# A change to a kernel

A Trainium2 kernel in raw Bass. Each change is traced through the code before it is run; then its result is given, and at the end why.

## The inputs

From the reference program:

~~~python
D_MODEL = 1024
BATCH = 1
SEQ = 512
DEPTH = 2
N_MEM = 256
N_HEADS = 4
HEAD_DIM = 64
BRANCH_W = N_HEADS * HEAD_DIM
N_BRANCH = 5
ROPE_THETA = 500000.0
ROT_64 = 16
ROT_32 = 8
Q_BLOCK = 128
IDX_HEADS = 8
IDX_DIM = 32
TOPK_MAX = 256
MOBA_BLOCK = 256
MOBA_TOPK = 3
MOBA_Q_CHUNK = 64
DIFF_DIM = 32
Q_LORA = 256
KV_LORA = 128
MLA_NOPE = 64
MLA_ROPE = 32
MLA_V = 64
DN_ALPHA = (2 * DEPTH) ** 0.25
DN_BETA = (8 * DEPTH) ** -0.25
LN_EPS = 1e-5
RMS_EPS = 1e-6
IN_LAYOUT = (
    ("a_q", BRANCH_W), ("a_k", BRANCH_W), ("a_v", BRANCH_W),
    ("i_q", IDX_HEADS * IDX_DIM), ("i_k", IDX_DIM), ("i_w", IDX_HEADS),
    ("b_q", BRANCH_W), ("b_k", BRANCH_W), ("b_v", BRANCH_W),
    ("c_q", BRANCH_W), ("c_k", BRANCH_W), ("c_v", BRANCH_W),
    ("d_cq", Q_LORA), ("d_ckv", KV_LORA), ("d_kr", MLA_ROPE),
    ("e_q", BRANCH_W),
    ("z", N_BRANCH * BRANCH_W),
    ("g", N_BRANCH * D_MODEL),
)
IN_WIDTH = sum(s for _, s in IN_LAYOUT)
def setup_inputs(seed: int = 0) -> dict:
    key = jax.random.key(seed)
    ks = jax.random.split(key, 16)
    f32 = jnp.float32
    def nrm(k, shape, scale):
        return jax.random.normal(k, shape, f32) * scale
    return {
        "x": nrm(ks[0], (BATCH, SEQ, D_MODEL), 1.0),
        "mem": nrm(ks[1], (BATCH, N_MEM, D_MODEL), 1.0),
        "ln0_g": 1.0 + nrm(ks[2], (D_MODEL,), 0.02),
        "ln0_b": nrm(ks[3], (D_MODEL,), 0.02),
        "w_in": nrm(ks[4], (DEPTH, D_MODEL, IN_WIDTH), D_MODEL ** -0.5),
        "mla_q_norm": 1.0 + nrm(ks[5], (DEPTH, Q_LORA), 0.02),
        "w_uq": nrm(ks[6], (DEPTH, Q_LORA, N_HEADS * (MLA_NOPE + MLA_ROPE)), Q_LORA ** -0.5),
        "mla_kv_norm": 1.0 + nrm(ks[7], (DEPTH, KV_LORA), 0.02),
        "w_ukv": nrm(ks[8], (DEPTH, KV_LORA, N_HEADS * (MLA_NOPE + MLA_V)), KV_LORA ** -0.5),
        "diff_lam": nrm(ks[9], (DEPTH, 4, DIFF_DIM), 0.1),
        "diff_norm": 1.0 + nrm(ks[10], (DEPTH, 2 * DIFF_DIM), 0.02),
        "w_mem_kv": nrm(ks[11], (DEPTH, D_MODEL, 2 * BRANCH_W), D_MODEL ** -0.5),
        "w_branch": nrm(ks[12], (DEPTH, N_BRANCH, BRANCH_W, D_MODEL), BRANCH_W ** -0.5 * DN_BETA),
        "w_out": nrm(ks[13], (DEPTH, D_MODEL, D_MODEL), D_MODEL ** -0.5 * DN_BETA),
        "ln_g": 1.0 + nrm(ks[14], (DEPTH, D_MODEL), 0.02),
        "ln_b": nrm(ks[15], (DEPTH, D_MODEL), 0.02),
    }
def setup_inputs(seed=0):
    import zlib
    import numpy as np
    out = dict(_drawn_inputs(seed))
    spreads = {}
    factors = {'mem': 7.104,
     'ln0_g': 2.775,
     'ln0_b': 2.668,
     'mla_q_norm': 8.0,
     'w_uq': 5.112,
     'mla_kv_norm': 8.0,
     'w_ukv': 3.924,
     'diff_lam': 8.0,
     'diff_norm': 8.0,
     'w_mem_kv': 6.735}
    for name, (base, spread) in spreads.items():
        noise = np.random.default_rng([zlib.crc32(name.encode()), seed]).standard_normal(out[name].shape)
        drawn = base * np.exp(spread * noise) if base else spread * noise
        out[name] = __import__('jax').numpy.asarray(drawn.astype(out[name].dtype))
    for name, factor in factors.items():
        out[name] = (out[name] * factor).astype(out[name].dtype)
    return out
~~~

## The kernel

This version passes the check below. Parts that the changes do not touch are left out, as marked.

~~~python
from contextlib import ExitStack
import numpy as np
import concourse.bass as bass
from concourse import mybir
F32 = mybir.dt.float32
F32R = mybir.dt.float32r
ALU = mybir.AluOpType
ACT = mybir.ActivationFunctionType
AX = mybir.AxisListType
P = 128
D = 1024
T = 512
DEPTH = 2
NT = T // P
KD = D // P
MEM = 256
NH = 4
HD = 64
BW = NH * HD
N_BRANCH = 5
IH, ID = 8, 32
TOPK = min(256, T // 4)
ROUNDS = TOPK // 8
QL, KVL = 256, 128
MR = 32
ROPE_THETA = 500000.0
ALPHA = (2 * DEPTH) ** 0.25
LN_EPS = 1e-5
RMS_EPS = 1e-6
MASKED = -1.0e30
TAKEN = -3.0e38
NAMES = [("a_q", BW), ("a_k", BW), ("a_v", BW), ("i_q", IH * ID), ("i_k", ID), ("i_w", IH),
         ("b_q", BW), ("b_k", BW), ("b_v", BW), ("c_q", BW), ("c_k", BW), ("c_v", BW),
         ("d_cq", QL), ("d_ckv", KVL), ("d_kr", MR), ("e_q", BW), ("z", N_BRANCH * BW), ("g", N_BRANCH * D)]
OFF = {}
_at = 0
for _n, _w in NAMES:
    OFF[_n] = _at
    _at += _w
IN_WIDTH = _at
BRANCH = {b: i for i, b in enumerate("ABCDE")}
SCALE = {"A": HD ** -0.5, "B": HD ** -0.5, "C": (HD // 2) ** -0.5, "D": (HD + MR) ** -0.5, "E": HD ** -0.5}
UNITS = NT * NH
CHUNKS = {
    "E": [(OFF["e_q"], BW), (OFF["z"] + 4 * BW, BW)],
    "IX": [(OFF["i_q"], IH * ID + ID + IH)],
    "A1": [(OFF["a_v"], BW), (OFF["z"], BW)], "A0": [(OFF["a_q"], 2 * BW)],
    "B1": [(OFF["b_v"], BW), (OFF["z"] + BW, BW)], "B0": [(OFF["b_q"], 2 * BW)],
    "C1": [(OFF["c_v"], BW), (OFF["z"] + 2 * BW, BW)], "C0": [(OFF["c_q"], 2 * BW)],
    "D0": [(OFF["d_cq"], QL + KVL + MR)], "D1": [(OFF["z"] + 3 * BW, BW)],
}
for _b in "ABCDE":
    for _c in range(2):
        CHUNKS[f"g{_b}{_c}"] = [(OFF["g"] + BRANCH[_b] * D + _c * 512, 512)]
WIDTH = {c: sum(w for _, w in r) for c, r in CHUNKS.items()}
WIDTH["O0"] = WIDTH["O1"] = 512
WIDTH["DU"] = 640
ORDER = ["IX", "E", "A1", "A0", "B1", "B0", "gE0", "gE1", "gB0", "gB1", "C0", "C1", "gA0", "gA1",
         "D0", "D1", "DU", "gC0", "gC1", "gD0", "gD1", "O0", "O1"]
LAG_T, LAG_V = 2, 3
def prep_steps(b, j):
    if b == "D":
        return [("qt", b, j), ("ev", b, j)]
    return ([("qt", b, j // 2)] if j % 2 == 0 else []) + [("ev", b, j)]
def att_steps(b):
    out = [] if b == "E" else [[x] for j in range(2) for x in prep_steps(b, j)]
    for i in range(UNITS + LAG_V):
        out.append([("V", b, i - LAG_V)] if i >= LAG_V else [])
        if 0 <= i - LAG_T < UNITS:
            out[-1].append(("T", b, i - LAG_T))
        out.append([("S", b, i)] if i < UNITS else [])
        if b != "E" and i in (4, 8):
            out[-1] += prep_steps(b, 1 + i // 4)
    return out
def diff_steps():
    out = [[x] for j in range(2) for x in prep_steps("C", j)]
    for i in range(UNITS + 5):
        first, second, third = [], [], []
        if i < UNITS:
            first.append(("S", "C", 2 * i))
            second.append(("S", "C", 2 * i + 1))
        if 0 <= i - 1 < UNITS:
            second.insert(0, ("W", i - 1))
            third.append(("T", "C", i - 1))
        if 0 <= i - 2 < UNITS:
            third.insert(0, ("V", "C", i - 2))
        if i in (4, 8):
            third += prep_steps("C", 1 + i // 4)
        out += [first, second, third]
    return [x for x in out if x]
PLACES = [
    ("top of tile 1", ("A1", 0, 1), ("A0", 1, 1), 0.0),
    ("index scores", ("E", 1, 0), ("A0", 1, 1), 0.0),
    ("index transposes", ("IX", 3, 2), ("E", 1, 1), 0.0),
    ("top of tile 2", ("A0", 2, 2), ("B1", 3, 3), 0.0),
    ("zero halves", ("A0", 3, 0), ("A0", 3, 0), 0.0),
    ("E queries", ("E", 3, 3), ("A1", 0, 1), 0.0),
    ("E attention", ("A1", 0, 2), ("A0", 3, 3), 0.0),
    ("E out", ("B1", 0, 1), ("B1", 1, 1), 0.0),
    ("top of tile 3", ("B0", 2, 1), ("gE1", 2, 3), 0.0),
    ("B attention", ("gE0", 0, 0), ("gE1", 3, 2), 0.0),
    ("B out", ("gE1", 3, 4), ("gB0", 0, 1), 0.0),
    ("norm gains", ("gB0", 1, 0), ("gB0", 1, 0), 0.0),
    ("A attention", ("gB0", 0, 1), ("gB1", 3, 2), 0.0),
    ("A out", ("gB1", 3, 4), ("C0", 0, 3), 0.0),
    ("lambda", ("gB1", 3, 3), ("C0", 0, 2), 0.0),
    ("C attention", ("gA0", 0, 0), ("D0", 2, 3), 0.0),
    ("D norms", ("D0", 3, 1), ("D1", 0, 2), 0.0),
    ("roots and C norms", ("D1", 1, 0), ("D1", 2, 3), 0.0),
    ("D latents", ("D1", 1, 1), ("D1", 3, 1), 0.0),
    ("C out", ("gC0", 0, 0), ("gC0", 0, 2), 0.0),
    ("D attention", ("gC0", 0, 1), ("gC1", 3, 2), 0.0),
    ("D out", ("gC1", 3, 4), ("gD0", 0, 1), 0.0),
]
def units(c):
    return 1 if c == "DU" else 4
WEIGHTS = [(c, u) for c in ORDER for u in range(units(c))]
def parts(c):
    return 5 if c[0] == "g" else 4
def size(c):
    return 10 * P if c[0] == "g" else 2 * WIDTH[c]
def plan():
    groups = []
    for c in ORDER:
        pairs = {"IX": (0,), "O1": (2,)}.get(c, ())
        for u in range(units(c)):
            if u in pairs:
                groups += [(c, u + i, t) for t in range(NT) for i in range(2)]
            elif u - 1 not in pairs:
                groups += [(c, u, t) for t in range(parts(c))]
    at = {g: i for i, g in enumerate(groups)}
    extra = [[] for _ in groups]
    def spread(steps, first, last, bend=0.0):
        a, b = at[first], at[last]
        for i, s in enumerate(steps):
            x = i / len(steps)
            extra[a + int((b - a + 1) * ((1 - bend) * x + bend * x * x) + 1e-6)].extend(s)
    for old, new in zip(WEIGHTS, WEIGHTS[3:]):
        extra[at[old + (parts(old[0]) - 1,)]].append(("split",) + new)
    start = [("split",) + w for w in WEIGHTS[:3]]
    start += [("mkv", 0), ("xj", 0, 0), ("xj", 0, 1), ("mkv", 1), ("xj", 1, 0), ("xj", 1, 1)]
    extra[at[(ORDER[0], 1, 0)]] += [("xj", 2, 0), ("xj", 2, 1)]
    extra[at[(ORDER[0], 1, 1)]] += [("xj", 3, 0), ("xj", 3, 1)]
    def tiles(*kind):
        return [[kind + (t,)] for t in range(NT)]
    idx = [[("I", t, h)] for t in range(1, NT) for h in range(IH)]
    tops = [[[(kind, t, r)] for r in range(ROUNDS) for kind in ("top", "take")] for t in range(NT)]
    steps_of = {
        "index transposes": tiles("ixj"), "index scores": idx, "top of tile 1": tops[1],
        "top of tile 2": tops[2], "top of tile 3": tops[3] + [[("KB",)]], "zero halves": [[("kz",)]],
        "E queries": [[("qt", "E", 0)], [("ev", "E", 0)], [("ev", "E", 1)], [("qt", "E", 1)], [("ev", "E", 2)], [("ev", "E", 3)]],
        "E attention": att_steps("E"), "A attention": att_steps("A"), "B attention": att_steps("B"),
        "C attention": diff_steps(), "D attention": att_steps("D"),
        "D norms": tiles("rms"), "D latents": tiles("cj"),
        "roots and C norms": [[("R",)]] + [[("F", j)] for j in range(NH)],
        "norm gains": [[("prm",)]], "lambda": [[("lam",)]],
    }
    for b in "EBACD":
        steps_of[f"{b} out"] = [[("yj", b, k)] for k in range(2)]
    for name, first, last, bend in PLACES:
        spread(steps_of[name], first, last, bend)
    for i in range(3):
        extra[at[("gD1", 3, i)]] += [("mj", 2 * i), ("mj", 2 * i + 1)]
    extra[at[("O0", 0, 0)]] += [("mj", 6), ("mj", 7)]
    extra[at[("O1", 3, 1)]] += [("l1", 0)]
    extra[at[("O1", 3, 2)]] += [("l1", 1), ("l2", 0)]
    extra[at[("O1", 3, 3)]] += [("l1", 2), ("l2", 1), ("l1", 3), ("l2", 2), ("l2", 3)]
    steps = list(start)
    for g, more in zip(groups, extra):
        steps.append(("grp",) + g)
        steps += more
    return steps
PLAN = plan()
def loads():
    out = []
    for c in ORDER:
        if c == "gB1":
            out.append(("prm", 0))
        out += [(c, u) for u in range(units(c))]
    return out
LOADS = loads()
NRAW, NW = 3, 3
UNIT = 10 * P
assert len(LOADS) % NRAW == 0
C_ID, C_MASK = 0, P
C_ROPE = C_MASK + T
R64, R32, RM = 0, 32, 48
ROPE_W = 48 + 2 * MR
C_LAM = C_ROPE + NT * ROPE_W
C_EPS = C_LAM + 2 * DEPTH
C_RE = C_EPS + 2
C_N = C_RE + 1
# ... lines 193 to 214 left out
    def __init__(self, sem, known):
        self.sem, self.n, self.base, self.known = sem, 0, 0, known
    def step(self, key, by=1):
        self.n += by
        self.known.setdefault(key, self.n - self.base if key[0] != "first" else self.n)
        return by
    def layer(self, layer):
        if layer == 1:
            self.known.setdefault("per_layer", self.n - self.base)
        if layer == 0:
            self.known["ahead"] = self.n
        self.base = self.n
    def at(self, layer, key):
        if key[0] == "first":
            return self.known.get(key, 1)
        return self.known.get("ahead", 0) + layer * self.known.get("per_layer", 0) + self.known.get(key, 1)
def build(nc, known, x, mem, ln0_g, ln0_b, w_in, mla_q_norm, w_uq, mla_kv_norm, w_ukv, diff_lam,
          diff_norm, w_mem_kv, w_branch, w_out, ln_g, ln_b, consts, out):
    with ExitStack() as ctx:
        def sb(name, shape, dt=F32):
            return ctx.enter_context(nc.sbuf_tensor(name, shape, dt))
        def tally(name):
            return Tally(ctx.enter_context(nc.semaphore(name)), known.setdefault(name, {}))
        X = sb("residual", [P, NT, D])
        XTH = sb("stationary_head", [P, KD, T], F32R)
        XTL = sb("stationary_rest", [P, KD, T], F32R)
        M = sb("merged", [P, NT, D])
        MK_RAW = M[:].rearrange("p t d -> p (t d)").rearrange("p (s k n) -> p s k n", s=2, k=4)
        MT = M[:].rearrange("p t d -> p (t d)").rearrange("p (b n) -> p b n", b=KD)
        RAW = sb("raw_weights", [P, NRAW, UNIT])
        WH = sb("weights_head", [P, NW, UNIT], F32R)
        WL = sb("weights_rest", [P, NW, UNIT], F32R)
        ST0 = sb("staged_features", [P, NT, 512])
        ST1 = sb("staged_features_2", [P, NT, 512])
        MEMT = ST1[:].rearrange("p t n -> p (t n)").rearrange("p (k n) -> p k n", k=KD)
        VZ = sb("values_and_gates", [P, 2, NT, 512])
        KC = sb("mla_keys", [P, NT, NH, HD + MR])
        TL = sb("score_operands", [P, 9, T], F32R)
        KLZ = sb("key_rests", [P, 2, T], F32R)
        YTH = sb("branch_out_T_head", [P, 2, T], F32R)
        YTL = sb("branch_out_T_rest", [P, 2, T], F32R)
        IX_STAGE = M[:, :, 0:(IH + 1) * 3 * ID].rearrange("p t (h r c) -> p t h r c", h=IH + 1, r=3)
        IX_Q = [None, YTH, YTL, KLZ]
        IX_K = TL[:, 8, :]
        SM = sb("probabilities", [P, 2, T])
        PT = sb("probabilities_T", [P, T])
        TH = sb("activated", [P, 2, 512])
        SC_W = [0, 0, 2 * P, 5 * P]
        SC = sb("index_scores", [P, 9 * P])
        IW = sb("index_weights", [P, NT, IH])
        LN_IN = VZ[:, 0, :, :].rearrange("p t n -> p (t n)")
        MEM_IN = VZ[:, 1, :, :].rearrange("p t n -> p (t n)").rearrange("p (t d) -> p t d", t=2)
        MV = sb("memory_values", [P, 2, BW])
        PRM_N = QL + KVL + HD + 4 * ID
        PRM = sb("layer_norms", [P, PRM_N])
        CN = sb("consts_sb", [P, C_N])
        JNK = KC[:, 0].rearrange("p h c -> p (h c)")[:, 0:QL]
        DS = sb("vector_scratch", [P, 512])
        DF = sb("diff_out", [P, BW])
        MAPS = [SM[:, 0, :], SM[:, 1, :], SC[:, 0:T], SC[:, T:2 * T]]
        CF = sb("map_factors", [P, 4])
        NMX = sb("negated_maxima", [P, 4])
        RS = sb("row_sums", [P, 2, 8])
        RI = sb("reciprocals", [P, 8])
        DEV = sb("deviations", [P, NT])
        MS = sb("mla_norm_sums", [P, NT, 4])
        CS = sb("diff_norm_sums", [P, 2, NH, NT])
        BNS = sb("half_tile_stats", [P, NT, 12])
        BN = sb("norm_stats", [P, 16])
        LAM = sb("lambdas", [P, 8])
        DN = PRM[:, QL + KVL:QL + KVL + HD]
        TOP = sb("top_eight", [P, 8])
        SPILL = nc.dram_tensor("memory_T_kept", (P, KD * MEM), F32, kind="Internal").ap()
        G = [ctx.enter_context(nc.psum_tensor(f"product{i}", [P, 512], F32)) for i in range(NT)]
        U = ctx.enter_context(nc.psum_tensor("branch_product", [P, 512], F32))
        S = ctx.enter_context(nc.psum_tensor("scores", [P, 512], F32))
        TP = ctx.enter_context(nc.psum_tensor("transposed", [P, 512], F32))
        O = ctx.enter_context(nc.psum_tensor("context", [P, 512], F32))
# ... lines 293 to 334 left out
        def new_layer(mine, layer):
            for c in mine:
                c.layer(layer)
        ident = CN[:, C_ID:C_ID + P]
        def mask(w):
            return CN[:, C_MASK + T - w:C_MASK + T]
        def rope(t, off, half):
            at = C_ROPE + t * ROPE_W + off
            return CN[:, at:at + 2 * half], CN[:, at + 2 * half:at + 3 * half], CN[:, at + 3 * half:at + 4 * half]
        def raw_slot(item):
            return LOADS.index(item) % NRAW
        def w_slot(L, item):
            return (L * len(WEIGHTS) + WEIGHTS.index(item)) % NW
        def unread(engine, L, item):
            i = WEIGHTS.index(item) - NW
            if L == 0 and i < 0:
                return
# ... lines 352 to 360 left out
        def unit(b, u):
            j, t = divmod(u, NT)
            return t, j, MEM if b == "E" else (t + 1) * P
        def score_unit(b, u):
            return unit(b, u // 2 if b == "C" else u)
        def staged(b):
            return ST0 if b in "AD" else ST1
        def rows(j):
            r = HD * (j % 2)
            return slice(r, r + HD), slice(HD - r, 2 * HD - r)
        def probs(b, u):
            return MAPS[u % 4] if b == "C" else MAPS[u % 2]
        def y_bank(k):
            return ("TP", TP) if k == 0 else ("U", U)
        def l_bank(t):
            return ("TP", TP) if t % 2 == 0 else ("U", U)
        def prep_source(b, j):
            if b == "E":
                return TP, None, 0
            if b == "C":
                return G[2], G[3], HD * (j % 2)
            return G[2], G[3], 0 if b == "D" else HD * (j % 2)
        def vz(b):
            return 0 if b in "AC" else 1
        def before(key_step):
            same = [s for s in PLAN if s[0] == key_step[0]]
            i = same.index(key_step)
            return same[i - 1] if i else None
        block = ctx.enter_context(nc.Block())
        @block.sync
        def _(sp):
            def load_x(t):
                sp.dma_start(X[:, t, :], x[0, t * P:(t + 1) * P, :]).then_inc(x_in[t].sem, x_in[t].step(("first", t), 16))
            def load_mk(L, kh):
                sp.dma_start(MK_RAW[:, kh], w_mem_kv[L, kh * 512:(kh + 1) * 512, :].rearrange(
                    "(k p) n -> p k n", p=P)).then_inc(mk_in[kh].sem, mk_in[kh].step(("mk",), 16))
            sp.dma_start(CN[:, 0:P], consts[:, 0:P]).then_inc(ident_in.sem, ident_in.step(("first", "i"), 16))
            for t in range(2):
                sp.dma_start(MEM_IN[:, t], mem[0, t * P:(t + 1) * P, :]).then_inc(mem_in[t].sem, mem_in[t].step(("first", "m"), 16))
            sp.dma_start(CN[:, P:], consts[:, P:]).then_inc(first_in.sem, first_in.step(("first", "c"), 16))
# ... lines 401 to 403 left out
            sp.dma_start(LN_IN[:, 0:D], ln0_g.partition_broadcast(P)).then_inc(first_ln_in.sem, first_ln_in.step(("first", 0), 16))
            load_x(1)
            sp.dma_start(LN_IN[:, D:2 * D], ln0_b.partition_broadcast(P)).then_inc(first_ln_in.sem, first_ln_in.step(("first", 1), 16))
# ... lines 407 to 430 left out
                        sp.wait_ge(spilled.sem, spilled.at(0, ("first",)))
                        sp.wait_ge(t_done.sem, t_done.at(L, ("k", "C", 1)))
                        sp.dma_start(MEMT, SPILL.rearrange("p (k n) -> p k n", k=KD)).then_inc(memt_in.sem, memt_in.step(("first",), 16))
# ... lines 434 to 476 left out
                sp.dma_start(out[0, t * P:(t + 1) * P, :], X[:, t, :]).then_inc(stored.sem, stored.step(("first", t), 16))
            sp.wait_ge(stored.sem, stored.at(0, ("first", NT - 1)))
        @block.gpsimd
        def _(pool):
            def offset(L, t, key, b):
                pool.wait_ge(gained.sem, gained.at(L, key))
                nc.gpsimd.tensor_tensor(X[:, t, :], X[:, t, :], b, ALU.add).then_inc(normed.sem, normed.step(key))
# ... lines 484 to 492 left out
                            pool.wait_ge(final.sem, final.at(L - 1, ("D", NH - 1)))
# ... lines 494 to 503 left out
        def _(pe):
            freed = {}
            def claim(bank):
                if bank in freed:
                    c, L, key = freed.pop(bank)
                    pe.wait_ge(c.sem, c.at(L, key))
            def product3(dst, sh, sl, mh, ml, start, stop):
                nc.tensor.matmul(dst, sh, mh, start=start, stop=False)
                nc.tensor.matmul(dst, sh, ml, start=False, stop=False)
                return nc.tensor.matmul(dst, sl, mh, start=False, stop=stop)
            pe.wait_ge(ident_in.sem, ident_in.at(0, ("first", "i")))
            for t in range(2):
                pe.wait_ge(mem_in[t].sem, mem_in[t].at(0, ("first", "m")))
# ... lines 517 to 521 left out
                        last.then_inc(t_done.sem, t_done.step(("first", "mem", j)))
                        freed[f"G{j}"] = (moved, 0, ("first", j))
            for L in range(DEPTH):
                new_layer([gemm, u_done, s_done, t_done, v_done, m_done], L)
                for step in PLAN:
                    kind = step[0]
                    if kind == "grp":
# ... lines 529 to 580 left out
                        if u == 3:
                            if c in ("A0", "B0", "C0", "IX"):
                                freed[f"G{t}"] = (copied, L, (c, t))
                            elif c[0] == "O":
                                freed[f"G{t}"] = (residual, L, (c, t))
                            elif c == "D0":
                                freed[f"G{t}"] = (gated, L, (c, t))
                            else:
# ... lines 589 to 597 left out
                                    pe.wait_ge(moved.sem, moved.at(0, ("first", j)))
                            else:
                                pe.wait_ge(memt_in.sem, memt_in.at(0, ("first",)))
# ... lines 601 to 617 left out
                            pe.wait_ge(gained.sem, gained.at(0, ("first", "last")))
                        elif L == 0:
                            pe.wait_ge(normed.sem, normed.at(0, ("first", t)))
# ... lines 621 to 639 left out
                    elif kind == "ixj":
                        t = step[1]
                        pe.wait_ge(roped.sem, roped.at(L, ("IX", t)))
                        for g, (name, bank) in enumerate((("TP", TP), ("S", S))):
                            if t == 0:
# ... lines 645 to 655 left out
                    elif kind == "cj":
                        t = step[1]
                        name, bank = l_bank(t)
                        claim(name)
                        pe.wait_ge(gated.sem, gated.at(L, ("D0", t)))
                        for i in range(3):
                            last = nc.tensor.transpose(bank[:, i * P:(i + 1) * P], ST0[:, t, i * P:(i + 1) * P], ident)
# ... lines 663 to 668 left out
                            pe.wait_ge(copied.sem, copied.at(L, ("E", NT - 1)))
# ... lines 670 to 744 left out
                        pe.wait_ge(moved.sem, moved.at(L, ("T", b, u)))
# ... lines 746 to 753 left out
        def _(act):
            th_n = [0]
            th_users = []
            def th_slot(L, key):
                n = th_n[0]
                if n >= 2:
                    Lo, ko = th_users[n - 2]
                    act.wait_ge(used.sem, used.at(Lo, ko))
                th_n[0] += 1
                th_users.append((L, key))
                return n % 2
            def copy(dst, src, scale=1.0):
                return nc.scalar.activation(dst, src, ACT.Copy, scale=scale)
            def chain(ins):
                ins.then_inc(a_chain.sem, a_chain.step(("n",)))
                act.wait_ge(a_chain.sem, a_chain.n)
            def normalize(L, t, key):
                act.wait_ge(summed.sem, summed.at(L, key + ("scale",)))
                nc.scalar.activation(X[:, t, :], X[:, t, :], ACT.Identity, bias=BN[:, 4 * t + 3:4 * t + 4],
                                     scale=BN[:, 4 * t + 2:4 * t + 3]).then_inc(scaled.sem, scaled.step(key))
            act.wait_ge(first_in.sem, first_in.at(0, ("first", "c")))
            for j in range(4):
                act.wait_ge(t_done.sem, t_done.at(0, ("first", "mem", j)))
                copy(MEMT[:, 2 * j:2 * j + 2, :], G[j][:].rearrange("p (k n) -> p k n", k=2)).then_inc(moved.sem, moved.step(("first", j)))
            act.wait_ge(moved.sem, moved.at(0, ("first", 3)))
            act.dma_start(SPILL.rearrange("p (k n) -> p k n", k=KD), MEMT).then_inc(spilled.sem, spilled.step(("first",), 16))
            for t in range(NT):
                act.wait_ge(summed.sem, summed.at(0, ("first", t)))
                nc.scalar.activation(DEV[:, t:t + 1], BN[:, 4 * t + 1:4 * t + 2], ACT.Sqrt,
                                     bias=CN[:, C_EPS:C_EPS + 1]).then_inc(rooted.sem, rooted.step(("first", t)))
                normalize(0, t, ("first", t))
            for L in range(DEPTH):
                new_layer([head, act_out, copied, exped, moved, rooted, scaled, squared, a_chain], L)
                for step in PLAN:
# ... lines 788 to 835 left out
                            act.wait_ge(s_done.sem, s_done.at(L, ("S", b, 8 * (j - 2) + 7 if b == "C" else 4 * (j - 2) + 3)))
# ... lines 837 to 851 left out
                            copy(TL[r, 4 + j if b == "E" else 2 * (j % 2), :], qs[r, :]).then_inc(moved.sem, moved.step(("evq", b, j)))
# ... lines 853 to 867 left out
                                             scale=-1.0, accum_out=RS[:, j % 2, 2 * t + u % 2 if b == "C" else t:(2 * t + u % 2 if b == "C" else t) + 1]).then_inc(exped.sem, exped.step((b, u)))
# ... lines 869 to 873 left out
                    elif kind == "lam":
                        act.wait_ge(summed.sem, summed.at(L, ("lam",)))
                        nc.scalar.activation(LAM[:, 2:4], LAM[:, 0:2], ACT.Exp).then_inc(rooted.sem, rooted.step(("lam",)))
                    elif kind == "R":
                        act.wait_ge(squared.sem, squared.at(L, ("D0", NT - 1)))
                        nc.scalar.activation(MS[:, :, 2:4], MS[:, :, 0:2], ACT.Sqrt,
                                             bias=CN[:, C_RE:C_RE + 1]).then_inc(rooted.sem, rooted.step(("D0",)))
                        act.wait_ge(summed.sem, summed.at(L, ("Cn", NH - 1)))
                        nc.scalar.activation(CS[:, 1], CS[:, 0], ACT.Sqrt, scale=1.0 / HD,
                                             bias=CN[:, C_RE:C_RE + 1]).then_inc(rooted.sem, rooted.step(("C",)))
                    elif kind == "grp":
# ... lines 885 to 887 left out
                        if c == "DU":
                            act.wait_ge(m_done.sem, m_done.at(L, ("du", t)))
                            act.wait_ge(inverted.sem, inverted.at(L, ("D0",)))
                            a, b = (S, O) if t % 2 == 0 else (U, TP)
                            copy(ST0[:, t, 0:384], a[:, 0:384], MS[:, t, 2:3]).then_inc(copied.sem, copied.step(("dq", t)))
                            kv = b[:].rearrange("p (h c) -> p h c", h=NH)
                            copy(VZ[:, 1, t, 0:BW].rearrange("p (h c) -> p h c", h=NH), kv[:, :, HD:2 * HD], MS[:, t, 3:4]).then_inc(copied.sem, copied.step(("dv", t)))
                            copy(KC[:, t, :, 0:HD], kv[:, :, 0:HD], MS[:, t, 3:4]).then_inc(copied.sem, copied.step(("dk", t)))
                        elif c in ("A0", "B0", "C0"):
                            act.wait_ge(gemm.sem, gemm.at(L, (c, 3, t)))
                            if c == "B0" and t == 0 and L == 0:
                                act.wait_ge(spilled.sem, spilled.at(0, ("first",)))
                            copy(staged(c[0])[:, t, :], G[t][:]).then_inc(copied.sem, copied.step((c, t)))
                        elif c == "IX":
                            act.wait_ge(gemm.sem, gemm.at(L, (c, 3, t)))
                            copy(IW[:, t, :], G[t][:, 288:296], scale=(IH * ID) ** -0.5).then_inc(copied.sem, copied.step(("iw", t)))
                            copy(ST0[:, t, 0:288], G[t][:, 0:288]).then_inc(copied.sem, copied.step((c, t)))
                        elif c in ("E", "A1", "B1", "C1", "D1"):
                            s = th_slot(L, (c, t))
                            act.wait_ge(gemm.sem, gemm.at(L, (c, 3, t)))
                            z0 = 0 if c == "D1" else BW
                            nc.scalar.activation(TH[:, s, 0:BW], G[t][:, z0:z0 + BW], ACT.Tanh, scale=0.5).then_inc(act_out.sem, act_out.step((c, t)))
                            if c != "D1":
                                copy(VZ[:, vz(c[0]), t, 0:BW], G[t][:, 0:BW]).then_inc(copied.sem, copied.step((c, t)))
                        elif c == "D0":
                            act.wait_ge(gemm.sem, gemm.at(L, (c, 3, t)))
                            copy(ST0[:, t, 384:416], G[t][:, 384:416]).then_inc(copied.sem, copied.step((c, t)))
                            if t > 0:
                                act.wait_ge(squared.sem, squared.at(L, (c, t - 1)))
                            chain(nc.scalar.activation(JNK, G[t][:, 0:QL], ACT.Square, scale=QL ** -0.5, accum_out=MS[:, t, 0:1]))
                            nc.scalar.activation(JNK[:, 0:KVL], G[t][:, QL:QL + KVL], ACT.Square, scale=KVL ** -0.5,
                                                 accum_out=MS[:, t, 1:2]).then_inc(squared.sem, squared.step((c, t)))
# ... lines 920 to 930 left out
        def _(dve):
            th_n = [0]
            latest = []
            def note(tally, key):
                latest[:] = [tally, tally.n + 1]
                return tally.step(key)
            def settle():
                if latest:
                    dve.wait_ge(latest[0].sem, latest[1])
            def go(ins):
                ins.then_inc(v_chain.sem, v_chain.step(("n",)))
            def chain(ins):
                ins.then_inc(v_chain.sem, v_chain.step(("n",)))
                dve.wait_ge(v_chain.sem, v_chain.n)
            def rotate(xv, heads, half, t, off, ticks):
# ... lines 946 to 949 left out
                go(nc.vector.tensor_tensor(r[:, :, 0:half], xv[:, :, half:2 * half],
                                           sn.unsqueeze(1).to_broadcast([P, heads, half]), ALU.mult))
                go(nc.vector.tensor_tensor(r[:, :, half:2 * half], xv[:, :, 0:half],
                                           sp_.unsqueeze(1).to_broadcast([P, heads, half]), ALU.mult))
                chain(nc.vector.tensor_tensor(c, xv[:, :, 0:2 * half],
                                              cc.unsqueeze(1).to_broadcast([P, heads, 2 * half]), ALU.mult))
                ins = nc.vector.tensor_tensor(xv[:, :, 0:2 * half], c, r, ALU.add)
                if ticks is None:
                    chain(ins)
                else:
                    ins.then_inc(roped.sem, note(roped, ticks))
            def half_stats(t, j):
                return nc.vector.bn_stats(BNS[:, t, 6 * j:6 * j + 6], X[:, t, j * 512:(j + 1) * 512])
            def stats(t, key):
                chain(half_stats(t, 1))
                nc.vector.bn_aggr(BN[:, 4 * t:4 * t + 2], BNS[:, t, :]).then_inc(summed.sem, note(summed, key))
            def scale(L, t, root_key, key):
                dve.wait_ge(rooted.sem, rooted.at(L, root_key))
                chain(nc.vector.reciprocal(BN[:, 4 * t + 2:4 * t + 3], DEV[:, t:t + 1]))
                nc.vector.scalar_tensor_tensor(out=BN[:, 4 * t + 3:4 * t + 4], in0=BN[:, 4 * t:4 * t + 1], scalar=-1.0,
                                               in1=BN[:, 4 * t + 2:4 * t + 3], op0=ALU.mult,
                                               op1=ALU.mult).then_inc(summed.sem, note(summed, key + ("scale",)))
            def gain(L, t, key, g):
                dve.wait_ge(scaled.sem, scaled.at(L, key))
                nc.vector.tensor_tensor(X[:, t, :], X[:, t, :], g, ALU.mult).then_inc(gained.sem, note(gained, key))
            dve.wait_ge(first_in.sem, first_in.at(0, ("first", "c")))
            for t in range(NT):
                dve.wait_ge(x_in[t].sem, x_in[t].at(0, ("first", t)))
# ... lines 978 to 980 left out
                    dve.wait_ge(first_ln_in.sem, first_ln_in.at(0, ("first", 1)))
# ... lines 982 to 985 left out
            dve.wait_ge(gained.sem, gained.at(0, ("first", NT - 1)))
            nc.vector.tensor_tensor(X[:, NT - 1, :], X[:, NT - 1, :], LN_IN[:, D:2 * D],
                                    ALU.add).then_inc(gained.sem, note(gained, ("first", "last")))
            for L in range(DEPTH):
                new_layer([masked, joined, topped, inverted, used, gated, roped, final, rest, summed, residual, gained, v_chain], L)
                for step in PLAN:
                    kind = step[0]
                    if kind == "rms":
                        t = step[1]
                        dve.wait_ge(squared.sem, squared.at(L, ("D0", t)))
                        nc.vector.tensor_tensor(ST0[:, t, 0:QL + KVL], G[t][:, 0:QL + KVL], PRM[:, 0:QL + KVL],
                                                ALU.mult).then_inc(gated.sem, note(gated, ("D0", t)))
                        rotate(ST0[:, t, 384:416].rearrange("p (h c) -> p h c", h=1), 1, MR // 2, t, RM, ("kr", t))
                    elif kind == "l1":
# ... lines 1000 to 1044 left out
                        dve.wait_ge(s_done.sem, s_done.at(L, ("I", NT - 1, IH - 1)))
# ... lines 1046 to 1080 left out
                    elif kind == "I":
# ... lines 1082 to 1086 left out
                        if h == 0:
                            nc.vector.tensor_scalar(dst, TH[:, s, 0:w], IW[:, t, h:h + 1], 0.0, ALU.mult, ALU.add).then_inc(used.sem, note(used, step))
                        else:
                            dve.wait_ge(used.sem, used.at(L, ("I", t, h - 1)))
                            nc.vector.scalar_tensor_tensor(out=dst, in0=TH[:, s, 0:w], scalar=IW[:, t, h:h + 1], in1=dst,
                                                           op0=ALU.mult, op1=ALU.add).then_inc(used.sem, note(used, step))
                        if h == IH - 1:
                            dve.wait_ge(used.sem, used.at(L, step))
                            chain(nc.vector.tensor_tensor(dst[:, t * P:w], dst[:, t * P:w], mask(P), ALU.add))
                    elif kind in ("top", "take"):
                        _, t, r = step
                        dst = SC[:, SC_W[t]:SC_W[t] + (t + 1) * P]
                        if kind == "take":
                            dve.wait_ge(topped.sem, topped.at(L, ("top", t, r)))
                            ins = nc.vector.match_replace(dst, TOP[:], dst, TAKEN)
                        else:
                            if r > 0:
                                dve.wait_ge(topped.sem, topped.at(L, ("take", t, r - 1)))
                            elif t > 1:
                                dve.wait_ge(topped.sem, topped.at(L, ("take", t - 1, ROUNDS - 1)))
                            ins = nc.vector.max(TOP[:], dst)
                        ins.then_inc(topped.sem, note(topped, step))
                    elif kind == "KB":
                        dve.wait_ge(topped.sem, topped.at(L, ("take", NT - 1, ROUNDS - 1)))
                        chain(nc.vector.tensor_scalar(SC[:], SC[:], TAKEN / 2, MASKED, ALU.is_gt, ALU.mult))
                    elif kind == "S":
                        _, b, u = step
                        t, j, w = score_unit(b, u)
                        dve.wait_ge(s_done.sem, s_done.at(L, step))
                        if b == "A" and t > 0:
                            bias = SC[:, SC_W[t]:SC_W[t] + w]
                        elif b == "E":
                            bias = CN[:, C_MASK:C_MASK + w]
                        else:
                            bias = mask(w)
                        nc.vector.tensor_tensor_reduce(probs(b, u)[:, 0:w], S[:, 0:w], bias, -SCALE[b], -TAKEN, ALU.add, ALU.min,
                                                       NMX[:, u % 4:u % 4 + 1]).then_inc(masked.sem, note(masked, (b, u)))
                    elif kind == "V":
                        _, b, u = step
                        t, j, w = unit(b, u)
                        if t < NT - 1:
                            continue
                        z = VZ[:, vz(b), :, BW + j * HD:BW + (j + 1) * HD]
                        o = O[:, 0:BW].rearrange("p (t c) -> p t c", t=NT)
                        scratch = DS[:, 0:BW].rearrange("p (t c) -> p t c", t=NT)
                        dve.wait_ge(v_done.sem, v_done.at(L, (b, u)))
                        settle()
                        if b != "C":
                            dve.wait_ge(used.sem, used.at(L, (b + "1" if b != "E" else b, NT - 1)))
                            chain(nc.vector.reciprocal(RI[:, 0:4], RS[:, j % 2, 0:4]))
                            nc.vector.tensor_tensor(scratch, o, RI[:, 0:4].unsqueeze(2).to_broadcast([P, NT, HD]),
                                                    ALU.mult).then_inc(summed.sem, note(summed, (b, j)))
                            settle()
                            nc.vector.scalar_tensor_tensor(out=z, in0=scratch, scalar=0.5, in1=z, op0=ALU.mult,
                                                           op1=ALU.mult).then_inc(final.sem, note(final, (b, j)))
                        else:
                            first_sums = RS[:, j % 2, :].rearrange("p (t c) -> p t c", c=2)[:, :, 0]
                            d4 = DF[:].rearrange("p (t c) -> p t c", t=NT)
                            chain(nc.vector.reciprocal(RI[:, 0:4], first_sums))
                            nc.vector.tensor_tensor(d4, o, RI[:, 0:4].unsqueeze(2).to_broadcast([P, NT, HD]),
                                                    ALU.mult).then_inc(summed.sem, note(summed, ("C", j)))
                            dve.wait_ge(summed.sem, summed.at(L, ("C", j)))
                            go(nc.vector.tensor_tensor(scratch, d4, d4, ALU.mult))
                            chain(nc.vector.tensor_tensor(z, z, d4, ALU.mult))
                            nc.vector.tensor_tensor(z, z, DN.unsqueeze(1).to_broadcast([P, NT, HD]),
                                                    ALU.mult).then_inc(gated.sem, note(gated, ("Cz", j)))
                            nc.vector.tensor_reduce(CS[:, 0, j, :], scratch, AX.X, ALU.add).then_inc(summed.sem, note(summed, ("Cn", j)))
                    elif kind == "lam":
                        dve.wait_ge(prm_copied.sem, prm_copied.at(L, ("prm",)))
                        settle()
                        dl = PRM[:, QL + KVL + HD:].rearrange("p (a b d) -> p a b d", a=2, b=2)
                        chain(nc.vector.tensor_tensor(DS[:, 0:2 * ID].rearrange("p (a d) -> p a d", a=2),
                                                      dl[:, :, 0, :], dl[:, :, 1, :], ALU.mult))
                        nc.vector.tensor_reduce(LAM[:, 0:2], DS[:, 0:2 * ID].rearrange("p (a d) -> p a d", a=2), AX.X,
                                                ALU.add).then_inc(summed.sem, note(summed, ("lam",)))
                        dve.wait_ge(rooted.sem, rooted.at(L, ("lam",)))
                        chain(nc.vector.tensor_tensor(LAM[:, 5:6], LAM[:, 3:4], LAM[:, 2:3], ALU.subtract))
                        chain(nc.vector.tensor_tensor(LAM[:, 4:5], LAM[:, 5:6], CN[:, C_LAM + L:C_LAM + L + 1], ALU.add))
                        chain(nc.vector.tensor_scalar(DN, DN,
                                                      CN[:, C_LAM + DEPTH + L:C_LAM + DEPTH + L + 1], None, ALU.mult))
                    elif kind == "W":
                        i = step[1]
                        t, j, w = unit("C", i)
                        first, second = (probs("C", 2 * i + m)[:, 0:w] for m in range(2))
                        rs = [RS[:, j % 2, 2 * t + m:2 * t + m + 1] for m in range(2)]
                        f = [CF[:, 2 * (i % 2) + m:2 * (i % 2) + m + 1] for m in range(2)]
                        dve.wait_ge(exped.sem, exped.at(L, ("C", 2 * i + 1)))
                        chain(nc.vector.reciprocal(f[0], rs[1]))
                        chain(nc.vector.scalar_tensor_tensor(out=f[1], in0=f[0], scalar=rs[0], in1=LAM[:, 4:5],
                                                             op0=ALU.mult, op1=ALU.mult))
                        nc.vector.scalar_tensor_tensor(out=first, in0=second, scalar=f[1], in1=first, op0=ALU.mult,
                                                       op1=ALU.add).then_inc(joined.sem, note(joined, step))
                    elif kind == "R":
                        dve.wait_ge(rooted.sem, rooted.at(L, ("D0",)))
                        nc.vector.reciprocal(MS[:, :, 2:4], MS[:, :, 2:4]).then_inc(inverted.sem, note(inverted, ("D0",)))
                        dve.wait_ge(rooted.sem, rooted.at(L, ("C",)))
                        nc.vector.reciprocal(CS[:, 1], CS[:, 1]).then_inc(inverted.sem, note(inverted, ("C",)))
                    elif kind == "F":
                        j = step[1]
                        z = VZ[:, 0, :, BW + j * HD:BW + (j + 1) * HD]
                        dve.wait_ge(inverted.sem, inverted.at(L, ("C",)))
                        dve.wait_ge(gated.sem, gated.at(L, ("Cz", j)))
                        nc.vector.tensor_tensor(z, z, CS[:, 1, j, :].unsqueeze(2).to_broadcast([P, NT, HD]),
                                                ALU.mult).then_inc(final.sem, note(final, ("C", j)))
                    elif kind == "grp":
                        _, c, u, t = step
                        if u < 3 and c[0] != "g" and c != "DU":
                            continue
                        if c == "DU":
                            dve.wait_ge(copied.sem, copied.at(L, ("dk", t)))
                            nc.vector.tensor_copy(KC[:, t, :, HD:HD + MR],
                                                  ST0[:, t, 384:416].unsqueeze(1).to_broadcast([P, NH, MR])).then_inc(v_chain.sem, v_chain.step(("n",)))
                            rotate(ST0[:, t, 0:384].rearrange("p (h c) -> p h c", h=NH)[:, :, HD:HD + MR], NH, MR // 2, t, RM, ("dq", t))
                        elif c in ("A0", "B0"):
                            dve.wait_ge(copied.sem, copied.at(L, (c, t)))
                            rotate(staged(c[0])[:, t, :].rearrange("p (h c) -> p h c", h=8), 8, 8, t, R64, (c, t))
                        elif c == "C0":
                            dve.wait_ge(copied.sem, copied.at(L, (c, t)))
                            rotate(ST1[:, t, :].rearrange("p (h c) -> p h c", h=16), 16, 4, t, R32, (c, t))
                        elif c == "IX":
                            dve.wait_ge(copied.sem, copied.at(L, (c, t)))
                            rotate(ST0[:, t, 0:288].rearrange("p (h c) -> p h c", h=9), 9, 4, t, R32, None)
                            x9 = ST0[:, t, 0:(IH + 1) * ID].rearrange("p (h c) -> p h c", h=IH + 1)
                            stage = IX_STAGE[:, t]
                            st_r = stage.bitcast(F32R)
                            go(nc.vector.tensor_copy(st_r[:, 0:IH, 0:2, :], x9[:, 0:IH, :].unsqueeze(2).to_broadcast([P, IH, 2, ID])))
                            chain(nc.vector.tensor_copy(st_r[:, IH, 0:3:2, :], x9[:, IH:IH + 1, :].to_broadcast([P, 2, ID])))
                            go(nc.vector.tensor_tensor(st_r[:, 0:IH, 2, :], x9[:, 0:IH, :], stage[:, 0:IH, 0, :], ALU.subtract))
                            nc.vector.tensor_tensor(st_r[:, IH, 1, :], x9[:, IH, :], stage[:, IH, 0, :],
                                                    ALU.subtract).then_inc(roped.sem, note(roped, (c, t)))
                        elif c in ("E", "A1", "B1", "C1", "D1"):
                            s = th_n[0] % 2
                            th_n[0] += 1
                            z0 = 0 if c == "D1" else BW
                            dve.wait_ge(act_out.sem, act_out.at(L, (c, t)))
                            if c != "D1":
                                dve.wait_ge(copied.sem, copied.at(L, (c, t)))
                            nc.vector.scalar_tensor_tensor(out=VZ[:, vz(c[0]), t, BW:2 * BW], in0=TH[:, s, 0:BW], scalar=1.0,
                                                           in1=G[t][:, z0:z0 + BW], op0=ALU.add,
                                                           op1=ALU.mult).then_inc(used.sem, note(used, (c, t)))
                        elif c[0] == "g":
                            if t != 4:
                                continue
                            s = th_n[0] % 2
                            th_n[0] += 1
                            m = MT[:, 4 * int(c[2]) + u, :]
                            dve.wait_ge(act_out.sem, act_out.at(L, (c, u)))
                            dve.wait_ge(u_done.sem, u_done.at(L, (c, u)))
                            if c[1] == "E":
                                nc.vector.scalar_tensor_tensor(out=m, in0=TH[:, s, :], scalar=1.0, in1=U[:], op0=ALU.add,
                                                               op1=ALU.mult).then_inc(used.sem, note(used, (c, u)))
                            else:
                                chain(nc.vector.scalar_tensor_tensor(out=TH[:, s, :], in0=TH[:, s, :], scalar=1.0, in1=U[:],
                                                                     op0=ALU.add, op1=ALU.mult))
                                nc.vector.tensor_tensor(m, m, TH[:, s, :], ALU.add).then_inc(used.sem, note(used, (c, u)))
                        elif c[0] == "O":
                            cc = int(c[1])
                            xc = X[:, t, cc * 512:(cc + 1) * 512]
                            dve.wait_ge(gemm.sem, gemm.at(L, (c, 3, t)))
                            nc.vector.scalar_tensor_tensor(out=xc, in0=G[t][:], scalar=0.5 / ALPHA, in1=xc, op0=ALU.mult,
                                                           op1=ALU.add).then_inc(residual.sem, note(residual, (c, t)))
                            dve.wait_ge(residual.sem, residual.at(L, (c, t)))
                            if cc == 0:
                                go(half_stats(t, 0))
                            else:
                                if t == 0:
                                    dve.wait_ge(ln_in.sem, ln_in.at(L, ("ln",)))
                                stats(t, ("ln", t))
_INS = ["x", "mem", "ln0_g", "ln0_b", "w_in", "mla_q_norm", "w_uq", "mla_kv_norm", "w_ukv", "diff_lam",
        "diff_norm", "w_mem_kv", "w_branch", "w_out", "ln_g", "ln_b"]
def kernel(**inputs):
# ... lines 1258 to 1264 left out
    for _ in range(2):
        nc = _bacc.Bacc("TRN2", target_bir_lowering=False, num_devices=1)
        args = [nc.dram_tensor(name, a.shape, _mybir.dt.from_np(a.dtype), kind="ExternalInput").ap()
                for name, a in arrays.items()]
        args.append(nc.dram_tensor("out_0_dram", (1, T, D), _mybir.dt.float32, kind="ExternalOutput").ap())
# ... lines 1270 to 1273 left out
~~~

## The check

Each version is built for the chip and then run in the instruction-level simulator with its race detector on. The run must end, and the outputs must be finite and agree with the reference within bounds. A version can fail by a data race, a semaphore race, a deadlock, NaN or inf, wrong values, a read of memory that it has not written, or a refusal by the build. The simulator fills memory that was never written with NaN and refuses most reads of bytes that still belong to an earlier tile.

## Change 1, to the kernel above

~~~diff
--- before.py
+++ after.py
@@ -63,7 +63,7 @@
         return [("qt", b, j), ("ev", b, j)]
     return ([("qt", b, j // 2)] if j % 2 == 0 else []) + [("ev", b, j)]
 def att_steps(b):
-    out = [] if b == "E" else [[x] for j in range(2) for x in prep_steps(b, j)]
+    out = [] if b == "E" else [[x] for j in range(2) for x in prep_steps(b, j)] + [[]]
     for i in range(UNITS + LAG_V):
         out.append([("V", b, i - LAG_V)] if i >= LAG_V else [])
         if 0 <= i - LAG_T < UNITS:
@@ -73,43 +73,44 @@
             out[-1] += prep_steps(b, 1 + i // 4)
     return out
 def diff_steps():
-    out = [[x] for j in range(2) for x in prep_steps("C", j)]
-    for i in range(UNITS + 5):
+    out = [[x] for j in range(2) for x in prep_steps("C", j)] + [[], []]
+    for i in range(UNITS + 4):
         first, second, third = [], [], []
+        if 0 <= i - 2 < UNITS:
+            first.append(("T", "C", i - 2))
         if i < UNITS:
             first.append(("S", "C", 2 * i))
             second.append(("S", "C", 2 * i + 1))
         if 0 <= i - 1 < UNITS:
             second.insert(0, ("W", i - 1))
-            third.append(("T", "C", i - 1))
-        if 0 <= i - 2 < UNITS:
-            third.insert(0, ("V", "C", i - 2))
+        if 0 <= i - 3 < UNITS:
+            third.append(("V", "C", i - 3))
         if i in (4, 8):
             third += prep_steps("C", 1 + i // 4)
         out += [first, second, third]
-    return [x for x in out if x]
+    return out
 PLACES = [
-    ("top of tile 1", ("A1", 0, 1), ("A0", 1, 1), 0.0),
-    ("index scores", ("E", 1, 0), ("A0", 1, 1), 0.0),
-    ("index transposes", ("IX", 3, 2), ("E", 1, 1), 0.0),
-    ("top of tile 2", ("A0", 2, 2), ("B1", 3, 3), 0.0),
     ("zero halves", ("A0", 3, 0), ("A0", 3, 0), 0.0),
-    ("E queries", ("E", 3, 3), ("A1", 0, 1), 0.0),
-    ("E attention", ("A1", 0, 2), ("A0", 3, 3), 0.0),
-    ("E out", ("B1", 0, 1), ("B1", 1, 1), 0.0),
-    ("top of tile 3", ("B0", 2, 1), ("gE1", 2, 3), 0.0),
-    ("B attention", ("gE0", 0, 0), ("gE1", 3, 2), 0.0),
+    ("index transposes", ("E", 0, 0), ("E", 1, 3), 0.0),
+    ("E queries", ("E", 3, 3), ("A1", 1, 2), 0.0),
+    ("E attention", ("A1", 1, 2), ("B1", 1, 0), 0.0),
+    ("index scores", ("E", 2, 0), ("A0", 1, 3), 0.0),
+    ("top of tile 1", ("A1", 0, 3), ("A0", 2, 0), 0.0),
+    ("top of tile 2", ("A0", 2, 1), ("B1", 3, 3), 0.0),
+    ("E out", ("B1", 1, 2), ("B1", 2, 1), 0.0),
+    ("B attention", ("gE0", 0, 4), ("gE1", 3, 3), 0.0),
+    ("top of tile 3", ("gE0", 0, 1), ("gE1", 2, 3), 0.0),
     ("B out", ("gE1", 3, 4), ("gB0", 0, 1), 0.0),
     ("norm gains", ("gB0", 1, 0), ("gB0", 1, 0), 0.0),
-    ("A attention", ("gB0", 0, 1), ("gB1", 3, 2), 0.0),
+    ("A attention", ("gB0", 0, 2), ("gB1", 3, 3), 0.0),
     ("A out", ("gB1", 3, 4), ("C0", 0, 3), 0.0),
     ("lambda", ("gB1", 3, 3), ("C0", 0, 2), 0.0),
-    ("C attention", ("gA0", 0, 0), ("D0", 2, 3), 0.0),
+    ("C attention", ("gA0", 0, 0), ("D0", 3, 1), 0.0),
     ("D norms", ("D0", 3, 1), ("D1", 0, 2), 0.0),
     ("roots and C norms", ("D1", 1, 0), ("D1", 2, 3), 0.0),
     ("D latents", ("D1", 1, 1), ("D1", 3, 1), 0.0),
     ("C out", ("gC0", 0, 0), ("gC0", 0, 2), 0.0),
-    ("D attention", ("gC0", 0, 1), ("gC1", 3, 2), 0.0),
+    ("D attention", ("gC0", 0, 2), ("gC1", 3, 3), 0.0),
     ("D out", ("gC1", 3, 4), ("gD0", 0, 1), 0.0),
 ]
 def units(c):
@@ -1171,9 +1172,9 @@
                         rs = [RS[:, j % 2, 2 * t + m:2 * t + m + 1] for m in range(2)]
                         f = [CF[:, 2 * (i % 2) + m:2 * (i % 2) + m + 1] for m in range(2)]
                         dve.wait_ge(exped.sem, exped.at(L, ("C", 2 * i + 1)))
-                        chain(nc.vector.reciprocal(f[0], rs[1]))
-                        chain(nc.vector.scalar_tensor_tensor(out=f[1], in0=f[0], scalar=rs[0], in1=LAM[:, 4:5],
-                                                             op0=ALU.mult, op1=ALU.mult))
+                        chain(nc.vector.reciprocal(f[1], rs[1]))
+                        chain(nc.vector.tensor_tensor(f[0], f[1], rs[0], ALU.mult))
+                        chain(nc.vector.tensor_tensor(f[1], f[0], LAM[:, 4:5], ALU.mult))
                         nc.vector.scalar_tensor_tensor(out=first, in0=second, scalar=f[1], in1=first, op0=ALU.mult,
                                                        op1=ALU.add).then_inc(joined.sem, note(joined, step))
                     elif kind == "R":
~~~

### Trace

1. The diff, hunk by hunk.
 - `att_steps`: appends one empty slot after the two leading preps (branches A, B, D). Only the spread positions change.
 - `diff_steps`: adds two empty slots, keeps empty slots, and runs the loop to `UNITS + 4`. `("T","C",i-2)` moves to the front of `first`, and `("V","C",i-3)` goes into `third`. Touches TP, PT, O, MAPS, and `t_done`, `moved`, `v_done`, `joined`.
 - `PLACES`: moves index transposes, index scores, tops, E queries, E out, and the E, B, A, C and D attention windows, and reorders the list. Touches TL, KLZ, SC, TH, TP, S.
 - `W`: replaces reciprocal plus `scalar_tensor_tensor` by reciprocal and two `tensor_tensor`. Touches CF, RS, LAM.

2. `att_steps`. The trip order stays `V(i-3)`, `T(i-2)`, then `S(i)`. At i=3 it gives V0, T1, S3. V(u) therefore still precedes T(u+1), and the empty slot adds no instruction.

3. `W` arithmetic. Is `f[1]` overwritten while still needed? f1 = 1/rs1, f0 = f1·rs0, f1 = f0·LAM[4]. The old form gave (1/rs1)·rs0·LAM[4], the same product. Each of the three goes through `chain`, which increments `v_chain` and waits on it. All operands are [P,1] float32 in SBUF, ordinary for VectorE. `f` uses columns 2(i%2)+m of the four-wide CF. Extra `v_chain` steps are counted by `Tally`, and the code is the same in both layers. This closes.

4. The C loop by hand. New order:
 - i=2: T0, S4 | W1, S5.
 - i=3: T1, S6 | W2, S7 | V0.
 - i=4: T2, S8 | W3, S9 | V1 and preps.
 - i=17: T15 | (nothing) | V14.
 - i=18: V15; i=19 is empty.
 Every unit has one T and one V. The old order at i=2 was S4 | W1, S5 | V0, T1, so V(u) came before T(u+1). Now T(u+1) comes before V(u), with two score steps between them.

5. Maps. T(i-2) reads `MAPS[2(i-2)%4]`, and S(2i) overwrites the same map: at i=4, T2 reads map 0 and S8 writes map 0. VectorE's `S` step waits on `s_done`, raised by a matmul issued after T2. By the Trainium skill's TensorE page, matmuls start and complete in program order, so T2 is finished by then. The second map, 2i+1, is read by W(i-2) on VectorE one trip earlier, and the chained steps of W(i-1), which come before S(2i+1), wait on `v_chain` increments of VectorE instructions issued after W(i-2), so that read is over. NMX[u%4] is rewritten four units later, after W(i-2) waited on `exped` of 2(i-2)+1. These close.

6. PT. It is `sb("probabilities_T", [P, T])`: one buffer with no slot index. At w=512 (t=3) a unit fills all of it, and every unit starts with t=0's first 128 columns. The PE's V step waits with `pe.wait_ge(moved.sem, moved.at(L, ("T", b, u)))`, a lower bound satisfied by unit u's evacuation and by any later one.
 Take i=3: T1 is transposed into TP once TP is free, which follows the move of T0. ScalarE can then copy TP to PT for unit 1. V0 has not been issued: PE still has S6 and S7 before it, and S7 needs the S bank released by VectorE. Question: what holds ScalarE's copy of unit 1 until V0 has read PT?

7. In the old order the answer was on the queue: V0 was issued before T1, so `t_done` of T1 implied that V0's matmuls had completed. The new order removes that edge. What is left would have to be an explicit wait by ScalarE on `v_done` of V0 in its `T` branch. That branch is left out, within lines 869 to 873, so it is not shown either way. The span is five lines between the exponential and `elif kind == "lam"`, room for an unpack, a width, the `t_done` wait and the copy with its increment. The sibling `S` step also takes its buffer reuse from PE order without a wait. No printed line orders V0's read against the unit 1 write.

8. If such a wait existed, would it deadlock? ScalarE would stand at T1 for V0; PE needs S6 and S7 first, released by VectorE's S6, W2 and S7. W2 waits `exped` of unit 5, done in trip 2. No cycle, so deadlock is not the likely form.

9. Other placements. Index scores: 24 steps over the 32 groups E(2,0) to A0(1,3). Tile 1's last head (step 7) lands at group offset 9, A1(0,1), before top of tile 1 at A1(0,3). Tile 2's last (step 15) is at offset 20, A1(3,0), before A0(2,1). Tile 3's last (step 23) is at offset 30, A0(1,2), before top of tile 3 at gE0(0,1). All hold.

10. KLZ serves as `IX_Q[3]`. The zero halves stay at A0(3,0), after the last index score, and VectorE there waits for `s_done` of `("I", NT - 1, IH - 1)`. Index transposes now span E(0,0) to E(1,3), after all IX groups, before scores at E(2,0). E queries put their last step at A1(1,1), before E attention at A1(1,2). E out at B1(1,2) follows attention ending by B1(1,0). `th_slot` follows plan order on ScalarE and VectorE alike, so TH slots agree.

11. C attention now ends by D0(3,1), where D norms begin. C's preps use G[2] and G[3] only up to trip 8, long before D0's last unit, and roots at D1(1,0) come after the last V. KB precedes A attention at gB0(0,2). No fault shows.

12. Weighing. The arithmetic and the placements hold in the printed lines. The swap of T(u+1) ahead of V(u) over a single PT is the one place where an ordering that PE's queue supplied disappears. ScalarE's write of PT for the next C unit is then unordered with PE's read, on every trip with a next unit. The race detector should meet this first, with wrong values as its numerical consequence. The residual doubt is the unprinted ScalarE `T` branch, where a `v_done` wait would make the version pass.

Verdict before the run: it fails with a data race (chance of passing: 30 in 100).

### Result

The version failed with a data race.

~~~text
RaceCondition: Single-core race (core 0)
READ(probabilities_T) without proper synchronization with prior op WRITE(probabilities_T) which is Activation instruction #323, but this READ is only synchronized with Activation instructions through #320.
Prior Instruction I-9643 : ACT Activation wait:S[transposes_done]>=90 out=[dt.float32@probabilities_T_set:[[512, 128], [1, 256]]] in=[dt.float32@transposed_set:[[512, 128], [1, 256]], 0, 1, 0] func=ActivationFunctionType.Copy  update:S[transposed_moved]++1
Current Instruction I-3281 :  PE Matmult wait:S[transposed_moved]>=105 out=[dt.float32@context_set:[[512, 128], [1, 64]]] in=[dt.float32@values_and_gates_set:[[4096, 128], [1, 64]], dt.float32@probabilities_T_set:[[512, 128], [1, 128]]] start_tensor_calc=True stop_tensor_calc=True tile_size=(128, 128) tile_position=(0, 0)  update:S[context_done]++1
~~~

## Trying a fix

Step 6 found this: I-3281, one matmul over 128 columns with start and stop set, fits a t=0 unit's V; its `transposed_moved` >= 105 reaches Activation #320 only. I-9643 (#323) is the next unit's 256-column PT copy. V(u) must precede T(u+1), as in `att_steps`.

~~~diff
--- before.py
+++ after.py
@@ -77,4 +77,6 @@
     for i in range(UNITS + 4):
         first, second, third = [], [], []
+        if 0 <= i - 3 < UNITS:
+            first.append(("V", "C", i - 3))
         if 0 <= i - 2 < UNITS:
             first.append(("T", "C", i - 2))
@@ -84,6 +86,4 @@
         if 0 <= i - 1 < UNITS:
             second.insert(0, ("W", i - 1))
-        if 0 <= i - 3 < UNITS:
-            third.append(("V", "C", i - 3))
         if i in (4, 8):
             third += prep_steps("C", 1 + i // 4)
~~~

With V(i-3) at the head of `first`, PE issues V(u) before T(u+1), so `t_done` of T(u+1) covers the read of PT. V(i-3) still follows the T(i-3) copy of trip i-1, so no wait cycle appears. V15 falls at i=18, inside the loop, and the slot count is unchanged. The moved windows remain the risk, since a fault there may have been hidden; the printed lines show none, so passing is likely. Chance of passing: 83 in 100.

The patched version passed the check.

The run confirms that V(u) before T(u+1) over one PT clears the race in the simulator; the patched version was not run on a chip. It cures the fault with an order PE's queue already supplies, and gives up the change's later V, which stood two slots after the next unit's T. "V(u) must precede T(u+1)" is too strong: a second PT slot, or a ScalarE wait on V's completion, could also serve. The empty last trip stays. The try's claim that no wait cycle appears leans on PE's `T` and `V` branches, which are partly left out; the run, which ended, bears it out.

## Why change 1 failed

The deciding rule is one buffer whose reuse is ordered by PE's queue. It comes from the code, where PT has no slot index, and from the Trainium skill's TensorE page, by which matmuls complete in program order. Before the change, `third` held V0 and then T1, so completion of T1 implied that V0's read was over. A chip would be harmed: engines run independently, so V could multiply the next unit's probabilities (not run).

The trace in hindsight. The forecast was right, by the right cause. Step 6 decided it by asking what holds the copy of unit 1 until V0 has read PT, and step 7 named the lost queue edge.

One false step: 8 says PE's S6 and S7 are "released by VectorE's S6, W2 and S7". VectorE's S7 waits `s_done.at(L, step)` for PE's S7 itself, so it cannot release it; VectorE's S5 and S6 are the earlier users of bank S. The no-cycle conclusion stands.

Step 7 rested on the left-out ScalarE `T` branch; the message settles that the copy itself waits on `transposes_done` alone, and the detected race that no earlier wait covers the read. Step 10's `kz` wait and the S bank release in steps 6 and 8 also lean on left-out lines. Step 9's offsets 9, 20 and 30 recount correctly. The patched version passed, so the check found no second fault behind the race.

To carry over. When a schedule change moves the producer of a later unit ahead of the consumer of the current one, check every buffer slot that the two share for a wait or another order that replaces the one the engine's queue gave.
